# Sliding-window attention rebuilt on split F32R operands, with transposes deferred into later products and the tensor engine kept in program order

A Trainium2 kernel in Tile, reviewed for correctness before it was run.

## The reference

~~~python
import jax, jax.numpy as jnp
from jax import lax
import numpy as np
D_MODEL = 2048
BATCH = 1
SEQ = 256
DEPTH = 1
RET_HEADS = 8
RET_QK_DIM = 128
RET_V_DIM = 256
RET_CHUNK = 128
RET_ROPE_BASE = 10000.0
SWA_Q_HEADS = 32
SWA_KV_HEADS = 8
SWA_HEAD_DIM = 64
SWA_WINDOW = 128
SWA_BLOCK = 128
D_FF = 5632
NORM_EPS = 1e-6
NEG_INF = -1e30
RET_QK_W = RET_HEADS * RET_QK_DIM
RET_V_W = RET_HEADS * RET_V_DIM
SWA_Q_W = SWA_Q_HEADS * SWA_HEAD_DIM
SWA_KV_W = SWA_KV_HEADS * SWA_HEAD_DIM
IN_SIZES = [RET_QK_W, RET_QK_W, RET_V_W, RET_V_W, SWA_Q_W, SWA_KV_W, SWA_KV_W, D_MODEL, D_MODEL]
IN_WIDTH = sum(IN_SIZES)
IN_SPLITS = [int(v) for v in np.cumsum(IN_SIZES)[:-1]]
N_MOD = 9
kernel_name = 'hybrid_retention_swa_macaron_adaln'
def rms_norm(x, gain):
    xf = x.astype(jnp.float32)
    y = xf * lax.rsqrt(jnp.mean(xf * xf, axis=-1, keepdims=True) + NORM_EPS)
    return (y * gain.astype(jnp.float32)).astype(x.dtype)
def modulate(h, shift, scale):
    return h * (1.0 + scale[:, None, :]) + shift[:, None, :]
def swiglu(h, w_gu, w_down):
    gate, up = jnp.split(h @ w_gu, 2, axis=-1)
    return (jax.nn.silu(gate) * up) @ w_down
def rotary(t, pos):
    half = t.shape[-1] // 2
    inv_freq = 1.0 / (RET_ROPE_BASE ** (jnp.arange(half, dtype=jnp.float32) / half))
    ang = pos[:, None] * inv_freq[None, :]
    cos = jnp.cos(ang)[None, :, None, :]
    sin = jnp.sin(ang)[None, :, None, :]
    t1, t2 = t[..., :half], t[..., half:]
    return jnp.concatenate([t1 * cos - t2 * sin, t2 * cos + t1 * sin], axis=-1)
def retention_chunkwise(q, k, v):
    b, s, h, dk = q.shape
    dv = v.shape[-1]
    C = RET_CHUNK
    n = s // C
    log_gamma = jnp.log(1.0 - 2.0 ** (-5.0 - jnp.arange(h, dtype=jnp.float32)))
    idx = jnp.arange(C, dtype=jnp.float32)
    diff = idx[:, None] - idx[None, :]
    intra_decay = jnp.where(diff[None] >= 0,
                            jnp.exp(log_gamma[:, None, None] * jnp.maximum(diff, 0.0)[None]), 0.0)
    k = k * (dk ** -0.5)
    qc = q.reshape(b, n, C, h, dk)
    kc = k.reshape(b, n, C, h, dk)
    vc = v.reshape(b, n, C, h, dv)
    scores = jnp.einsum('bnqhd,bnkhd->bnhqk', qc, kc) * intra_decay[None, None]
    intra = jnp.einsum('bnhqk,bnkhe->bnqhe', scores, vc)
    k_decay = jnp.exp(log_gamma[None, :] * (C - 1.0 - idx[:, None]))
    chunk_kv = jnp.einsum('bnkhd,kh,bnkhe->nbhde', kc, k_decay, vc)
    chunk_decay = jnp.exp(log_gamma * C)[None, :, None, None]
    def step(state, kv):
        return chunk_decay * state + kv, state
    _, prev = lax.scan(step, jnp.zeros((b, h, dk, dv), jnp.float32), chunk_kv)
    q_decay = jnp.exp(log_gamma[None, :] * (idx[:, None] + 1.0))
    cross = jnp.einsum('bnqhd,nbhde->bnqhe', qc, prev) * q_decay[None, None, :, :, None]
    return (intra + cross).reshape(b, s, h, dv)
def swa_with_sinks(q, k, v, sinks):
    b, s, hq, d = q.shape
    hkv = k.shape[2]
    g = hq // hkv
    L = SWA_BLOCK
    n = s // L
    qb = q.reshape(b, n, L, hkv, g, d)
    def band(t):
        tp = jnp.pad(t, ((0, 0), (L, 0), (0, 0), (0, 0)))
        prev = tp[:, :s].reshape(b, n, L, hkv, d)
        cur = t.reshape(b, n, L, hkv, d)
        return jnp.concatenate([prev, cur], axis=2)
    kb, vb = band(k), band(v)
    logits = jnp.einsum('bnqhgd,bnkhd->bnhgqk', qb, kb).astype(jnp.float32) * (d ** -0.5)
    iq = jnp.arange(L)[:, None]
    ik = jnp.arange(2 * L)[None, :]
    rel = iq + L - ik
    blk = jnp.arange(n)[:, None, None]
    valid = (rel >= 0)[None] & (rel < SWA_WINDOW)[None] & (blk * L - L + ik[None] >= 0)
    logits = jnp.where(valid[None, :, None, None], logits, NEG_INF)
    sink = jnp.broadcast_to(sinks.reshape(hkv, g).astype(jnp.float32)[None, None, :, :, None, None],
                            logits.shape[:-1] + (1,))
    probs = jax.nn.softmax(jnp.concatenate([logits, sink], axis=-1), axis=-1)[..., :-1]
    out = jnp.einsum('bnhgqk,bnkhd->bnqhgd', probs.astype(v.dtype), vb)
    return out.reshape(b, s, hq * d)
def token_mixing(h, w_in, w_ret_branch, w_swa_branch, w_out, sinks):
    b, s, _ = h.shape
    rq, rk, rv, rg, sq, sk, sv, gl_ret, gl_swa = jnp.split(h @ w_in, IN_SPLITS, axis=-1)
    pos = jnp.arange(s, dtype=jnp.float32)
    rq = rotary(rq.reshape(b, s, RET_HEADS, RET_QK_DIM).astype(jnp.float32), pos)
    rk = rotary(rk.reshape(b, s, RET_HEADS, RET_QK_DIM).astype(jnp.float32), pos)
    rv = rv.reshape(b, s, RET_HEADS, RET_V_DIM).astype(jnp.float32)
    ro = retention_chunkwise(rq, rk, rv)
    ro = ro * lax.rsqrt(jnp.mean(ro * ro, axis=-1, keepdims=True) + NORM_EPS)
    ro = (jax.nn.silu(rg.astype(jnp.float32)) * ro.reshape(b, s, RET_V_W)).astype(h.dtype)
    y_ret = ro @ w_ret_branch
    so = swa_with_sinks(sq.reshape(b, s, SWA_Q_HEADS, SWA_HEAD_DIM),
                        sk.reshape(b, s, SWA_KV_HEADS, SWA_HEAD_DIM),
                        sv.reshape(b, s, SWA_KV_HEADS, SWA_HEAD_DIM), sinks)
    y_swa = so @ w_swa_branch
    merged = jax.nn.sigmoid(gl_ret) * y_ret + jax.nn.sigmoid(gl_swa) * y_swa
    return merged @ w_out
def setup_inputs(seed: int = 0) -> dict:
    key = jax.random.key(seed)
    ks = jax.random.split(key, 18)
    f32 = jnp.float32
    D = D_MODEL
    def nrm(k, shape, scale):
        return jax.random.normal(k, shape, f32) * scale
    return {
        'x': nrm(ks[0], (BATCH, SEQ, D), 1.0),
        'c': nrm(ks[1], (BATCH, D), 1.0),
        'w_ada': nrm(ks[2], (DEPTH, D, N_MOD * D), 0.5 * D ** -0.5),
        'b_ada': nrm(ks[3], (DEPTH, N_MOD * D), 0.01),
        'norm_ffn1': 1.0 + nrm(ks[4], (DEPTH, D), 0.02),
        'w_ffn1_gu': nrm(ks[5], (DEPTH, D, 2 * D_FF), D ** -0.5),
        'w_ffn1_down': nrm(ks[6], (DEPTH, D_FF, D), D_FF ** -0.5),
        'norm_mix': 1.0 + nrm(ks[7], (DEPTH, D), 0.02),
        'w_in': nrm(ks[8], (DEPTH, D, IN_WIDTH), D ** -0.5),
        'w_ret_branch': nrm(ks[9], (DEPTH, RET_V_W, D), RET_V_W ** -0.5),
        'w_swa_branch': nrm(ks[10], (DEPTH, SWA_Q_W, D), SWA_Q_W ** -0.5),
        'w_out': nrm(ks[11], (DEPTH, D, D), D ** -0.5),
        'sinks': nrm(ks[12], (DEPTH, SWA_Q_HEADS), 1.0),
        'norm_ffn2': 1.0 + nrm(ks[13], (DEPTH, D), 0.02),
        'w_ffn2_gu': nrm(ks[14], (DEPTH, D, 2 * D_FF), D ** -0.5),
        'w_ffn2_down': nrm(ks[15], (DEPTH, D_FF, D), D_FF ** -0.5),
        'norm_final': 1.0 + nrm(ks[16], (D,), 0.02),
    }
def reference(x, c, w_ada, b_ada, norm_ffn1, w_ffn1_gu, w_ffn1_down, norm_mix, w_in,
              w_ret_branch, w_swa_branch, w_out, sinks, norm_ffn2, w_ffn2_gu, w_ffn2_down,
              norm_final):
    b = x.shape[0]
    c_act = jax.nn.silu(c)
    for l in range(DEPTH):
        mod = (c_act @ w_ada[l] + b_ada[l]).reshape(b, N_MOD, D_MODEL)
        h = modulate(rms_norm(x, norm_ffn1[l]), mod[:, 0], mod[:, 1])
        x = x + 0.5 * mod[:, 2][:, None, :] * swiglu(h, w_ffn1_gu[l], w_ffn1_down[l])
        h = modulate(rms_norm(x, norm_mix[l]), mod[:, 3], mod[:, 4])
        x = x + mod[:, 5][:, None, :] * token_mixing(h, w_in[l], w_ret_branch[l], w_swa_branch[l],
                                                      w_out[l], sinks[l])
        h = modulate(rms_norm(x, norm_ffn2[l]), mod[:, 6], mod[:, 7])
        x = x + 0.5 * mod[:, 8][:, None, :] * swiglu(h, w_ffn2_gu[l], w_ffn2_down[l])
    return rms_norm(x, norm_final)
_drawn_inputs = setup_inputs
def setup_inputs(seed=0):
    import zlib
    import numpy as np
    out = dict(_drawn_inputs(seed))
    spreads = {}
    factors = {'b_ada': 6.85,
     'norm_ffn1': 8.0,
     'norm_mix': 8.0,
     'sinks': 64.0,
     'norm_ffn2': 21.86,
     'norm_final': 8.57}
    for name, (base, spread) in spreads.items():
        noise = np.random.default_rng([zlib.crc32(name.encode()), seed]).standard_normal(out[name].shape)
        drawn = base * np.exp(spread * noise) if base else spread * noise
        out[name] = __import__('jax').numpy.asarray(drawn.astype(out[name].dtype))
    for name, factor in factors.items():
        out[name] = (out[name] * factor).astype(out[name].dtype)
    return out
~~~

## The kernel before

This version passed the check below.

Parts that the change does not touch are left out, as marked.

~~~python
from contextlib import ExitStack
import numpy as np
import concourse.bass as bass
import concourse.tile as tile
from concourse import mybir
from concourse._compat import with_exitstack
F32 = mybir.dt.float32
F32R = mybir.dt.float32r
AF = mybir.ActivationFunctionType
ALU = mybir.AluOpType
AX = mybir.AxisListType
PSUM = bass.MemoryType.PSUM
P = 128
S = 256
D = 2048
DFF = 5632
NT = S // P
KD = D // P
KF = DFF // P
CH = 512
KB = 4
EPS = 1e-6
RAWS = 4
EARLY = 6
RH, RDK, RDV = 8, 128, 256
QH, KVH, HD = 32, 8, 64
O_RQ, O_RK, O_RV, O_RG = 0, 1024, 2048, 4096
O_SQ, O_SK, O_SV, O_GR, O_GS = 6144, 8192, 8704, 9216, 11264
C_ID = 0
C_COS = C_ID + P
C_SIN = C_COS + NT * 64
C_MASK = C_SIN + NT * 64
C_DEC = C_MASK + 3 * P
C_END = C_DEC + RH * 2 * P
def constants():
# ... lines 36 to 42 left out
    causal = np.where(i[None, :] <= i[:, None], 0.0, -1e30).astype(f)
    before = np.where(i[None, :] > i[:, None], 0.0, -1e30).astype(f)
    lg = np.log(1.0 - 2.0 ** (-5.0 - np.arange(RH, dtype=np.float64)))
    dq = i[None, :] - i[:, None]
    dec = np.zeros((P, RH, 2, P))
    for h in range(RH):
        dec[:, h, 0] = np.where(dq >= 0, np.exp(lg[h] * np.maximum(dq, 0)), 0.0)
        dec[:, h, 1] = np.exp(lg[h] * (dq + P))
    dec *= RDK**-0.5
    return np.ascontiguousarray(
        np.concatenate(
            [
                np.eye(P),
                cos.transpose(1, 0, 2).reshape(P, -1),
                sin.transpose(1, 0, 2).reshape(P, -1),
                causal,
                before,
                causal,
                dec.reshape(P, -1),
            ],
            axis=1,
        ).astype(f)
    )
@with_exitstack
def layer_kernel(
    ctx: ExitStack,
    tc: tile.TileContext,
    x,
# ... lines 71 to 85 left out
    norm_final,
    consts,
    out,
):
    nc = tc.nc
    ctx.enter_context(tc.manual_schedule(engines={mybir.EngineType.SP}))
    b_ada = b_ada[0]
    one = ctx.enter_context(tc.tile_pool(name="one", bufs=1))
    raws = ctx.enter_context(tc.tile_pool(name="raws", bufs=RAWS))
    wsp = ctx.enter_context(tc.tile_pool(name="wsp", bufs=3))
    asp = ctx.enter_context(tc.tile_pool(name="asp", bufs=2))
    slots = ctx.enter_context(tc.tile_pool(name="slots", bufs=4))
    tmp = ctx.enter_context(tc.tile_pool(name="tmp", bufs=5))
    two = ctx.enter_context(tc.tile_pool(name="two", bufs=2))
    psa = ctx.enter_context(tc.tile_pool(name="psa", bufs=4, space=PSUM))
    psm = ctx.enter_context(tc.tile_pool(name="psm", bufs=2, space=PSUM))
    psd = ctx.enter_context(tc.tile_pool(name="psd", bufs=2, space=PSUM))
    uid = [0]
    def nm(s):
        uid[0] += 1
        return f"{s}_{uid[0]}"
    def acc_bank():
        return psa.tile([P, CH], F32, tag="acc", name=nm("pa"))
    def bank():
        return psm.tile([P, CH], F32, tag="ps", name=nm("ps"))
    def side_bank():
        return psd.tile([P, CH], F32, tag="pd", name=nm("pd"))
    def t512():
        return tmp.tile([P, CH], F32, tag="t512", name=nm("t"))
    def a512():
        return t512()
    def slot():
        return slots.tile([P, KD * S], F32, tag="slot", name=nm("slot"))
    def small(n, tag):
        return two.tile([P, n], F32, tag=tag, name=nm(tag))
    small_c = one.tile([P, C_DEC], F32, tag="small_c", name="small_c")
    ident = small_c[:, C_ID : C_ID + P]
    c_row = one.tile([P, D], F32, tag="row", name="c_row")[0:1, :]
# ... lines 124 to 134 left out
    x_sb = one.tile([P, NT, D], F32, tag="x", name="x_sb")
    eps = one.tile([P, 1], F32, tag="eps", name="eps")
# ... lines 137 to 139 left out
    sink_b = one.tile([P, QH], F32, tag="sink", name="sink_b")
    cact = one.tile([P, D], F32, tag="cact", name="cact")
# ... lines 142 to 145 left out
    gains = one.tile([P, 3, KD], F32, tag="gains", name="gains")
    bcols = one.tile([P, 9, KD], F32, tag="bcols", name="bcols")
# ... lines 148 to 160 left out
    modc = one.tile([P, 9, KD], F32, tag="modc", name="modc")
    AQ = 4
# ... lines 163 to 179 left out
    def ada_sums():
        return two.tile([P, KD, AQ], F32, tag="sums", name=nm("sums"))
# ... lines 182 to 187 left out
    def raw_row():
        raw = raws.tile([P, KB, CH], F32, tag="raw", name=nm("raw"))
# ... lines 190 to 197 left out
    def conditioning(outputs, place, ahead):
        tiles = [(m, k) for m, _, _ in outputs for k in range(KD)]
        held = {}
        step = 0
        for m, gain, row in outputs:
            sums = ada_sums()
            for k in range(KD):
                for q in range(AQ):
                    for i in range(step // AQ, min((step + ahead) // AQ + 1, len(tiles))):
                        if i not in held:
                            held[i] = place()
                            ada_load(*tiles[i], held[i])
                    ada_pass(k, held[step // AQ], sums, q)
                    step += 1
                    if k == KD - 1 and q == AQ - 1:
                        ada_end(m, slice(0, KD), sums, gain)
                        if row is not None:
                            gate_out(m, row)
                    yield
    def gate_out(m, row):
        ps = bank()
        nc.tensor.transpose(ps[:KD, :P], modc[:, m, :], ident)
        flat = t512()[:KD, :P]
        nc.scalar.mul(flat, ps[:KD, :P], row)
        nc.gpsimd.dma_start(gate_d[m // 3].rearrange("(k p) -> k p", p=P), flat)
    def gate_row():
        return one.tile([P, D], F32, tag="row", name=nm("row"))
    gate_d = [tc.dram_tile([D], F32, name=f"gate_d{i}") for i in range(3)]
    def gate_load(row, m):
        nc.gpsimd.dma_start(row, gate_d[m // 3][None, :].broadcast_to([P, D]))
    pace = {"steps": iter(()), "rate": 0.0, "due": 0.0}
    def set_pace(outputs, halves, place, ahead, idle=0):
        assert next(pace["steps"], None) is None
        pace["steps"] = conditioning(outputs, place, ahead)
        pace["rate"] = len(outputs) * KD * AQ / (halves - idle)
        pace["due"] = -idle * pace["rate"]
    def tick():
        pace["due"] += pace["rate"]
        while pace["due"] >= 1.0:
            pace["due"] -= 1.0
            next(pace["steps"], None)
    side = []
    def step():
        while side:
            try:
                next(side[0])
                break
            except StopIteration:
                side.pop(0)
    def load(w, kb, c0):
        raw = raws.tile([P, KB, CH], F32, tag="raw", name=nm("raw"))
        nc.sync.dma_start(
            raw,
            w[kb * KB * P : (kb + 1) * KB * P, c0 : c0 + CH].rearrange(
                "(k p) n -> p k n", p=P
            ),
        )
        return raw
    def products(banks, ah, al, wh, wl, starts, ends, halves=range(NT)):
        n = ah.shape[1]
        for j in range(n):
            first, last = starts and j == 0, ends and j == n - 1
            for t in halves:
                ts = slice(t * P, (t + 1) * P)
                ps = banks[t]
                nc.tensor.matmul(ps, ah[:, j, ts], wh[:, j, :], start=first, stop=False)
                nc.tensor.matmul(ps, al[:, j, ts], wh[:, j, :], start=False, stop=False)
                nc.tensor.matmul(ps, ah[:, j, ts], wl[:, j, :], start=False, stop=last)
    def split(pool, tag, src, n, hi_engine="act"):
        k = src.shape[1]
        hi = pool.tile([P, 2, n], F32R, tag=tag + "h", name=nm(tag + "h"))[:, :k, :]
        lo = pool.tile([P, 2, n], F32R, tag=tag + "l", name=nm(tag + "l"))[:, :k, :]
        nc.scalar.copy(hi, src)
        nc.vector.tensor_sub(lo, src, hi.bitcast(F32))
        return hi, lo
    def pair_tile():
        return asp.tile([P, 2, CH], F32, tag="a", name=nm("a"))
    class Held:
        def __init__(self):
            self.hi = one.tile([P, KD, S], F32R, tag="hh", name=nm("hh"))
            self.lo = one.tile([P, KD, S], F32R, tag="hl", name=nm("hl"))
        def pair(self, k2):
            return self.hi[:, 2 * k2 : 2 * k2 + 2, :], self.lo[:, 2 * k2 : 2 * k2 + 2, :]
    class Whole:
        def __init__(self, tiles):
            self.tiles = tiles
        def pair(self, k2, home=None):
            t = self.tiles[k2 * 2 // KD]
            j = (2 * k2) % KD
            v = t.rearrange("p (k s) -> p k s", s=S)[:, j : j + 2, :]
            if home is None:
                home = pair_tile()
            hi, lo = (
                home[:, i].rearrange("p (k s) -> p k s", k=2).bitcast(F32R) for i in range(2)
            )
            nc.scalar.copy(hi, v)
            nc.vector.tensor_sub(lo, v, hi.bitcast(F32))
            return hi, lo
    def gemm_part(act, w, col0s, banks, kb, KT, ready=None):
        pairs = [act.pair(kb * 2 + h) for h in range(2)]
        for i, c0 in enumerate(col0s):
            raw = load(w, kb, c0) if ready is None else None
            for h in range(2):
                if ready is None:
                    wh, wl = split(wsp, "w", raw[:, 2 * h : 2 * h + 2, :], CH)
                else:
                    wh, wl = ready[h].hi, ready[h].lo
                ah, al = pairs[h]
                products(
                    banks[i], ah, al, wh, wl, kb + h == 0, kb * KB + 2 * h + 2 == KT
                )
                tick()
    def gemm(act, w, col0s, KT=KD, ready=None):
        banks = [[acc_bank() for _ in range(NT)] for _ in col0s]
        for kb in range(KT // KB):
            gemm_part(act, w, col0s, banks, kb, KT, ready if kb == 0 else None)
            step()
        return banks
    def home_tile():
        return slots.tile([P, 2, KD * P], F32R, tag="slot", name=nm("home"))
    def weight(w, kb, c0, home=None):
        raw = load(w, kb, c0)
        def part(h):
            src = raw[:, 2 * h : 2 * h + 2, :]
            if home is None:
                return split(wsp, "w", src, CH)
            hi, lo = (
                home[:, i].rearrange("p (k n) -> p k n", n=CH)[:, 2 * h : 2 * h + 2, :]
                for i in range(2)
            )
            nc.scalar.copy(hi, src)
            nc.vector.tensor_sub(lo, src, hi.bitcast(F32))
            return hi, lo
        return part
    class Piece:
        def __init__(self, raw, h, home=None, at=0):
            self.src = raw[:, 2 * h : 2 * h + 2, :]
            if home is None:
                self.hi = wsp.tile([P, 2, CH], F32R, tag="wh", name=nm("wh"))
                self.lo = wsp.tile([P, 2, CH], F32R, tag="wl", name=nm("wl"))
            else:
                self.hi, self.lo = (
                    home[:, i].rearrange("p (k n) -> p k n", n=CH)[:, 2 * at : 2 * at + 2, :]
                    for i in range(2)
                )
        def cast(self):
            nc.scalar.copy(self.hi, self.src)
        def rest(self):
            nc.vector.tensor_sub(self.lo, self.src, self.hi.bitcast(F32))
        def both(self):
            self.cast()
            self.rest()
            return self
    def transpose_to(dest, src_of, n, ps=None):
        ps = ps or bank()
        for j in range(n):
            nc.tensor.transpose(ps[:, j * P : (j + 1) * P], src_of(j), ident)
        nc.any.tensor_copy(dest, ps[:, : n * P])
    def rsqrt(v, n):
        r = small(n, f"rs{n}")
        q = small(n, f"rq{n}")
        nc.scalar.activation(r, v, AF.Sqrt)
        nc.vector.reciprocal(r, r)
        nc.vector.tensor_mul(q, r, r)
        nc.vector.tensor_mul(q, q, v)
        nc.vector.tensor_scalar(
            out=q, in0=q, scalar1=-0.5, scalar2=1.5, op0=ALU.mult, op1=ALU.add
        )
        nc.vector.tensor_mul(r, r, q)
        return r
    def square_sum(dest, src):
        nc.scalar.activation(side_bank(), src, AF.Square, accum_out=dest)
    def root_table():
        nc.scalar.activation(small(1, "root"), eps, AF.Sqrt)
    def inv_rms(ssq, t):
# ... lines 373 to 376 left out
        nc.vector.tensor_reduce(
            out=s, in_=ssq[:, t * 4 : (t + 1) * 4], axis=AX.X, op=ALU.add
        )
        nc.scalar.activation(r, s, AF.Sqrt, bias=eps, scale=1.0 / D)
        nc.vector.tensor_scalar(
            out=v, in0=s, scalar1=1.0 / D, scalar2=EPS, op0=ALU.mult, op1=ALU.add
        )
        nc.vector.reciprocal(r, r)
        nc.vector.scalar_tensor_tensor(
            out=q, in0=v, scalar=r, in1=r, op0=ALU.mult, op1=ALU.mult
        )
        nc.vector.tensor_scalar(
            out=q, in0=q, scalar1=-0.5, scalar2=1.5, op0=ALU.mult, op1=ALU.add
        )
        nc.vector.tensor_mul(r, r, q)
        return r
    def modulated(held, k, src, m_shift, act=False):
        h = t512()[:, :S]
        scale = modc[:, m_shift + 1, k : k + 1]
        shift = modc[:, m_shift, k : k + 1]
# ... lines 397 to 415 left out
    class Block:
# ... lines 417 to 419 left out
        def modulate(self):
            m = self.m_shift
            for j in range(KB):
# ... lines 423 to 425 left out
                shift = modc[:, m, k : k + 1]
                src = self.pss[j // 2][:, j % 2 * P : (j % 2 + 1) * P]
                if j < 2:
                    nc.scalar.activation(
                        self.h[:, js], src, AF.Identity, bias=shift, scale=scale
                    )
                else:
                    nc.vector.tensor_scalar(
                        out=self.h[:, js], in0=src, scalar1=scale, scalar2=shift,
                        op0=ALU.mult, op1=ALU.add,
                    )
            h4 = self.h.rearrange("p (k s) -> p k s", s=P)
            at = slice(self.kb * KB, (self.kb + 1) * KB), slice(self.t * P, (self.t + 1) * P)
            self.h4, self.hi, self.lo = h4, self.held.hi[:, at[0], at[1]], self.held.lo[:, at[0], at[1]]
            nc.scalar.copy(self.hi, h4)
            return self
        def rest(self):
            nc.vector.tensor_sub(self.lo, self.h4, self.hi.bitcast(F32))
    def add_gated(bank, t, c0, gate, ssq):
        y = t512()
        xs = x_sb[:, t, c0 : c0 + CH]
        nc.vector.tensor_mul(y, bank, gate[:, c0 : c0 + CH])
        nc.vector.tensor_add(xs, xs, y)
        ci = c0 // CH
        square_sum(ssq[:, t * 4 + ci : t * 4 + ci + 1], xs)
    def swiglu_up(banks_g, banks_u, tiles, ci, parts=None):
        k0 = ci * KB
        dest = tiles[k0 // KD].rearrange("p (k s) -> p k s", s=S)
        kk = k0 % KD
        for t in range(NT):
            s = t512()
            g, u = banks_g[t], banks_u[t]
            if parts is not None:
                nc.vector.tensor_add(s, g, parts[0][t])
                nc.vector.tensor_add(parts[1][t], u, parts[1][t])
                g, u = s, parts[1][t]
            nc.scalar.activation(s, g, AF.Silu)
            nc.vector.tensor_mul(s, s, u)
            transpose_to(
                dest[:, kk : kk + KB, t * P : (t + 1) * P],
                lambda j: s[:, j * P : (j + 1) * P],
                KB,
            )
    def ffn_up(held, w, tiles, first, bg=None, ready=None):
        for ci in range(first, DFF // CH):
            bg = bg or gemm(held, w, [ci * CH])[0]
            bu = gemm(held, w, [DFF + ci * CH], ready=ready)[0]
            swiglu_up(bg, bu, tiles, ci)
            bg = ready = None
    ORDERED = {mybir.EngineType.PE, mybir.EngineType.DVE, mybir.EngineType.Activation}
    def down_product(act, w, gate, KT, before, after):
        ssq = small(NT * 4, "ssq")
        banks = gemm(act, w, [0, CH], KT=KT)
# ... lines 479 to 482 left out
        banks = [[acc_bank() for _ in range(NT)] for _ in c0s]
        nb = KT // KB
        for kb in range(nb - 3):
            gemm_part(act, w, c0s, banks, kb, KT)
        with tc.manual_schedule(engines=ORDERED):
            a, b = nb - 2, nb - 1
            home = home_tile().rearrange("p i (h n) -> p (i h) n", h=2)
            pairs, late = {}, {}
            def late_product(t, kb, h):
                piece = late[kb, h]
                products(
                    banks[1], *pairs[kb][h], piece.hi, piece.lo,
                    kb + h == 0, kb == b and h == 1, [t],
                )
            def late_pieces(kb):
# ... lines 498 to 541 left out
    def into_norm(m_shift, w, c0, c1):
        held = Held()
        banks = []
        parts, ready = {}, []
        def before():
            raw, place = load(w, 0, c0), home_tile()
            for h in range(2):
# ... lines 549 to 553 left out
        def after(ssq, add, tail):
            def run(t, kb, hs):
                terms = []
                for of_lo in (0, 1):
# ... lines 558 to 703 left out
    def load_blocks(n, ks):
        raw = raws.tile([P, KB, CH], F32, tag="raw", name=nm("raw"))
# ... lines 706 to 710 left out
        return raw
    def visit(n, ks, raw, ends, step=2):
        starts = n not in banks
        if starts:
            banks[n] = [acc_bank() for _ in range(NT)]
        for a in range(0, len(ks), step):
# ... lines 717 to 719 left out
            products(
# ... lines 721 to 725 left out
                starts and a == 0,
                b == len(ks) and ends,
            )
    def to_parts(n):
        for p, b in zip(part_of(n), banks.pop(n)):
            if n in moved:
                nc.vector.tensor_add(p, p, b)
            else:
                nc.scalar.copy(p, b)
        moved.add(n)
    for _ in group(groups[0]):
        pass
    for g, ks in enumerate(groups):
        final = g == len(groups) - 1
        order = chunks if g % 2 == 0 else chunks[::-1]
        coming = iter(()) if final else group(groups[g + 1])
        due = 0 if final else 2 * len(groups[g + 1])
        stay = () if final else order[-2:]
        for i, n in enumerate(order):
            visit(n, ks, load_blocks(n, ks), n not in stay)
            last = len(order) - 2
            for _ in range((i + 1) * due // last - i * due // last if i < last else i == last):
                next(coming, None)
            if n in stay:
                continue
            if not final:
                to_parts(n)
            elif n % 2:
                swiglu_up(
                    banks.pop(n - 1), banks.pop(n), tiles, n // 2, (part_of(n - 1), part_of(n))
                )
    gate = gate_row()
    tiles.append(slot())
    place = two_rows()
    set_pace([(2, None, 0.5), (4, 1, None), (3, None, None)], 154, place, AQ)
    ffn_up(held, gu, tiles, EARLY)
    gate_load(gate, 2)
    wi = w_in[0]
    held, head, ready, *calls = into_norm(3, wi, O_SK, O_SV)
    down_product(Whole(tiles), dn, gate, KF, *calls)
    dec = one.tile([P, D], F32, tag="row", name="dec")
    nc.gpsimd.dma_start(dec, consts[:, C_DEC:])
    set_pace([(7, 2, None), (6, None, None), (5, None, 1.0)], 262, raw_row, 2, 8)
    def in_chunk(c0, ready=None):
        return gemm(held, wi, [c0], ready=ready)[0]
    nc.gpsimd.dma_start(small_c[:, C_COS:], consts[:, C_COS:C_DEC])
    nc.gpsimd.dma_start(sink_b, sinks.broadcast_to([P, QH]))
    x_d = tc.dram_tile([P, NT, D], F32, name="x_d")
    for t in range(NT):
        nc.gpsimd.dma_start(x_d[:, t, :], x_sb[:, t, :])
    skt = one.tile([P, NT, D], F32, tag="x", name="skt").rearrange(
        "p i (h s) -> p i h s", h=KVH
    )
    VW = HD + KVH * P
    b = in_chunk(O_SV, ready)
    for t in range(NT):
        for g in range(2):
            kd = t512()
            nc.vector.tensor_copy(
                kd.rearrange("p (h a d) -> p h a d", h=4, a=2),
                head[t][:, g * 256 : (g + 1) * 256]
                .rearrange("p (h d) -> p h d", h=4)[:, :, None, :]
                .broadcast_to([P, 4, 2, HD]),
            )
            ps = bank()
            for j in range(4):
                js = slice(j * P, (j + 1) * P)
                nc.tensor.transpose(ps[:, js], kd[:, js], ident)
            for i in range(2):
                hs = slice(i * HD, (i + 1) * HD)
                nc.any.tensor_copy(
                    skt[hs, i, g * 4 : g * 4 + 4, t * P : (t + 1) * P],
                    ps[hs].rearrange("p (h s) -> p h s", h=4),
                )
    nc.vector.memset(skt[HD:, 0], 0.0)
    nc.vector.memset(skt[:HD, 1], 0.0)
    sv = slot()[:, : NT * VW].rearrange("p (t n) -> p t n", t=NT)
    nc.vector.memset(sv, 0.0)
    for t in range(NT):
        nc.any.tensor_copy(
            sv[:, t, HD:].rearrange("p (h d) -> p h d", h=KVH)[:, :, :HD],
            b[t].rearrange("p (h d) -> p h d", h=KVH),
        )
    qo = slot().rearrange("p (k s) -> p k s", s=S)
    mask = small_c[:, C_MASK : C_MASK + 3 * P]
    def window_weights(pair):
        kv = pair // 2
        lg = pair_tile()[:, :, : 3 * P]
        for i in range(2):
            ps = side_bank()
            nc.tensor.matmul(
                ps[:, :P], qo[:, pair, :P], skt[:, i, kv, :P], start=True, stop=True
            )
            nc.tensor.matmul(
                ps[:, P : 3 * P], qo[:, pair, P:], skt[:, i, kv, :], start=True, stop=True
            )
            nc.vector.scalar_tensor_tensor(
                out=lg[:, i, :],
                in0=ps[:, : 3 * P],
                scalar=HD**-0.5,
                in1=mask,
                op0=ALU.mult,
                op1=ALU.add,
            )
        mx = small(4, "mx")
        m2 = mx.rearrange("p (t i) -> p t i", t=2)
        nc.vector.tensor_reduce(out=m2[:, 0, :], in_=lg[:, :, :P], axis=AX.X, op=ALU.max)
        nc.vector.tensor_reduce(out=m2[:, 1, :], in_=lg[:, :, P:], axis=AX.X, op=ALU.max)
        sb = sink_b[:, 2 * pair : 2 * pair + 2]
        nc.vector.tensor_tensor(
            out=m2, in0=m2, in1=sb[:, None, :].broadcast_to([P, 2, 2]), op=ALU.max
        )
        ng = small(4, "ng")
        nc.vector.tensor_scalar(out=ng, in0=mx, scalar1=-1.0, scalar2=None, op0=ALU.mult)
        se = small(4, "se")
        nc.vector.tensor_tensor(
            out=se.rearrange("p (t i) -> p t i", t=2),
            in0=ng.rearrange("p (t i) -> p t i", t=2),
            in1=sb[:, None, :].broadcast_to([P, 2, 2]),
            op=ALU.add,
        )
        nc.scalar.activation(se, se, AF.Exp)
        sm = small(4, "sm")
        for t in range(2):
            for i in range(2):
                seg = lg[:, i, :P] if t == 0 else lg[:, i, P:]
                z = 2 * t + i
                nc.scalar.activation(
                    seg, seg, AF.Exp, bias=ng[:, z : z + 1], accum_out=sm[:, z : z + 1]
                )
        nc.vector.tensor_add(sm, sm, se)
        nc.vector.reciprocal(sm, sm)
        for t in range(2):
            for i in range(2):
                seg = lg[:, i, :P] if t == 0 else lg[:, i, P:]
                z = 2 * t + i
                nc.vector.tensor_scalar(
                    out=seg, in0=seg, scalar1=sm[:, z : z + 1], scalar2=None, op0=ALU.mult
                )
        return lg
    def window_values(pair, lg):
        kv = pair // 2
        prs = []
        for i in range(2):
            pr = a512()
            transpose_to(
                pr[:, : 3 * P], lambda j: lg[:, i, j * P : (j + 1) * P], 3, side_bank()
            )
            prs.append(pr)
        po = side_bank()
        for i, pr in enumerate(prs):
            vs = slice(kv * P + (1 - i) * HD, kv * P + (1 - i) * HD + P)
            first, last = i == 0, i == 1
            nc.tensor.matmul(po[:, :P], sv[:, 0, vs], pr[:, :P], start=first, stop=last)
        for i, pr in enumerate(prs):
            vs = slice(kv * P + (1 - i) * HD, kv * P + (1 - i) * HD + P)
            first, last = i == 0, i == 1
            nc.tensor.matmul(
                po[:, P:S], sv[:, 0, vs], pr[:, P : 2 * P], start=first, stop=False
            )
            nc.tensor.matmul(
                po[:, P:S], sv[:, 1, vs], pr[:, 2 * P : 3 * P], start=False, stop=last
            )
        nc.any.tensor_copy(qo[:, pair, :], po[:, :S])
    before = []
    def window(pair):
        lg = window_weights(pair)
        yield
        if before:
            window_values(*before.pop())
        before.append((pair, lg))
        if pair == QH // 2 - 1:
            yield
            window_values(*before.pop())
        yield
    for ci in range(4):
        b = in_chunk(O_SQ + ci * CH)
        for t in range(NT):
            u = t512()
            nc.any.tensor_copy(u, b[t])
            transpose_to(
                qo[:, ci * 4 : ci * 4 + 4, t * P : (t + 1) * P],
                lambda j: u[:, j * P : (j + 1) * P],
                4,
            )
        side += [window(pair) for pair in range(ci * 4, ci * 4 + 4)]
    qk = slot().rearrange("p (a h s) -> p a h s", a=2, h=RH)
    for a, off in ((0, O_RQ), (1, O_RK)):
        for ci in range(2):
            b = in_chunk(off + ci * CH)
            for t in range(NT):
                u = t512()
                v = t512()
                p4 = b[t].rearrange("p (h a d) -> p h a d", h=4, a=2)
                u4 = u.rearrange("p (h a d) -> p h a d", h=4, a=2)
                v4 = v.rearrange("p (h a d) -> p h a d", h=4, a=2)
# ... lines 922 to 928 left out
                for i in range(2):
                    nc.vector.tensor_mul(
                        v4[:, :, i, :],
                        p4[:, :, 1 - i, :],
                        sin[:, None, :].broadcast_to([P, 4, 64]),
                    )
                nc.vector.tensor_sub(u4[:, :, 0, :], u4[:, :, 0, :], v4[:, :, 0, :])
                nc.vector.tensor_add(u4[:, :, 1, :], u4[:, :, 1, :], v4[:, :, 1, :])
                transpose_to(
                    qk[:, a, ci * 4 : ci * 4 + 4, t * P : (t + 1) * P],
                    lambda j: u[:, j * P : (j + 1) * P],
                    4,
                )
    vo = slot().rearrange("p (t n) -> p t n", t=NT)
    def retention(h):
        ps = side_bank()
        nc.tensor.matmul(
            ps[:, :S], qk[:, 1, h, :P], qk[:, 0, h, :], start=True, stop=True
        )
        nc.tensor.matmul(
            ps[:, S : S + P], qk[:, 1, h, P:], qk[:, 0, h, P:], start=True, stop=True
        )
        sc = a512()
        dh = dec[:, h * S : (h + 1) * S]
        nc.vector.tensor_mul(sc[:, :S], ps[:, :S], dh)
        nc.vector.tensor_mul(sc[:, S : S + P], ps[:, S : S + P], dh[:, :P])
        yield
        hv = slice(h * RDV, (h + 1) * RDV)
        po = side_bank()
        nc.tensor.matmul(po[:, :RDV], sc[:, :P], vo[:, 0, hv], start=True, stop=True)
        nc.tensor.matmul(po[:, RDV:], sc[:, P:S], vo[:, 0, hv], start=True, stop=False)
        nc.tensor.matmul(
            po[:, RDV:], sc[:, S : S + P], vo[:, 1, hv], start=False, stop=True
        )
        v = small(NT, "rvar")
        junk = a512()
        for t in range(NT):
            nc.scalar.activation(
                junk[:, t * RDV : (t + 1) * RDV],
                po[:, t * RDV : (t + 1) * RDV],
                AF.Square,
                accum_out=v[:, t : t + 1],
            )
        nc.vector.tensor_scalar(
            out=v, in0=v, scalar1=1.0 / RDV, scalar2=EPS, op0=ALU.mult, op1=ALU.add
        )
        r = rsqrt(v, NT)
        for t in range(NT):
            nc.vector.tensor_scalar(
                out=vo[:, t, hv],
                in0=po[:, t * RDV : (t + 1) * RDV],
                scalar1=r[:, t : t + 1],
                scalar2=None,
                op0=ALU.mult,
            )
        yield
    for ci in range(4):
        b = in_chunk(O_RV + ci * CH)
        for t in range(NT):
            nc.any.tensor_copy(vo[:, t, ci * CH : (ci + 1) * CH], b[t])
        side += [retention(h) for h in (2 * ci, 2 * ci + 1)]
    def gates(p):
        sg = slot().rearrange("p (g i t n) -> p g i t n", g=2, i=2, t=NT)
        for g, off in ((0, O_GR), (1, O_GS)):
            for i in range(2):
                b = in_chunk(off + (2 * p + i) * CH)
                for t in range(NT):
                    nc.scalar.activation(sg[:, g, i, t, :], b[t], AF.Sigmoid)
        return sg
    first = gates(0)
    while side:
        step()
    rot = slot().rearrange("p (k s) -> p k s", s=S)
    for ci in range(4):
        b = in_chunk(O_RG + ci * CH)
        for t in range(NT):
            u = t512()
            nc.scalar.activation(u, b[t], AF.Silu)
            nc.vector.tensor_mul(u, u, vo[:, t, ci * CH : (ci + 1) * CH])
            transpose_to(
                rot[:, ci * 4 : ci * 4 + 4, t * P : (t + 1) * P],
                lambda j: u[:, j * P : (j + 1) * P],
                4,
            )
    gate = gate_row()
    mt = slot().rearrange("p (k s) -> p k s", s=S)
    a_ret = Whole([rot.rearrange("p k s -> p (k s)")])
    a_swa = Whole([qo.rearrange("p k s -> p (k s)")])
    for p in range(2):
        sg = first if p == 0 else gates(p)
        c0s = [(2 * p + i) * CH for i in range(2)]
        for g, a, w in ((1, a_swa, w_swa_branch), (0, a_ret, w_ret_branch)):
# ... lines 1021 to 1023 left out
                    nc.vector.tensor_mul(sg[:, g, i, t, :], sg[:, g, i, t, :], banks[i][t])
        for i in range(2):
            for t in range(NT):
                m = sg[:, 0, i, t, :]
                nc.vector.tensor_add(m, m, sg[:, 1, i, t, :])
                k0 = (2 * p + i) * KB
                transpose_to(
                    mt[:, k0 : k0 + KB, t * P : (t + 1) * P],
                    lambda j: m[:, j * P : (j + 1) * P],
                    KB,
                )
    gate_load(gate, 5)
    x_sb = one.tile([P, NT, D], F32, tag="x", name="x_sb")
    for t in range(NT):
        nc.gpsimd.dma_start(x_sb[:, t, :], x_d[:, t, :])
    a_m = Whole([mt.rearrange("p k s -> p (k s)")])
    held, head, ready, *calls = into_norm(6, w_ffn2_gu[0], 0, DFF)
    down_product(a_m, w_out[0], gate, KD, *calls)
    gate = gate_row()
    tiles = [slot() for _ in range(3)]
    set_pace([(8, None, 0.5)], 160, raw_row, 2, 8)
    ffn_up(held, w_ffn2_gu[0], tiles, 0, head, ready)
    gf = one.tile([P, KD * S], F32, tag="hh", name="gf")[:, :D]
    nc.gpsimd.dma_start(gf, norm_final[None, :].broadcast_to([P, D]))
    gate_load(gate, 8)
    def final(ssq, add, tail):
        for t in range(NT):
            o = [t512() for _ in range(4)]
            def scaled(ci):
                cs = slice(ci * CH, (ci + 1) * CH)
                nc.vector.tensor_mul(o[ci], x_sb[:, t, cs], gf[:, cs])
            for ci in range(3):
# ... lines 1056 to 1062 left out
            for ci in range(4):
                if ci != 1:
                    nc.vector.tensor_scalar(
                        out=o[ci], in0=o[ci], scalar1=r, scalar2=None, op0=ALU.mult
                    )
                else:
                    nc.scalar.mul(o[ci], o[ci], r)
                nc.sync.dma_start(out[0, t * P : (t + 1) * P, ci * CH : (ci + 1) * CH], o[ci])
    down_product(Whole(tiles), w_ffn2_down[0], gate, KF, lambda: (), final)
_INS = [
    "x",
# ... lines 1074 to 1090 left out
_OUTS = [((1, S, D), "float32")]
def kernel(**inputs):
# ... lines 1093 to 1102 left out
    for name, v in given.items():
        a = _np.ascontiguousarray(v)
        arrays[f"in_{name}_dram"] = a
        args.append(
            nc.dram_tensor(
# ... lines 1108 to 1110 left out
    for i, (shape, dtype) in enumerate(_OUTS):
        dt = _mybir.dt.from_np(_np.dtype(dtype))
        args.append(nc.dram_tensor(f"out_{i}_dram", shape, dt, kind="ExternalOutput").ap())
# ... lines 1114 to 1119 left out
~~~

## The change

The window attention moves from plain fp32 matmuls to F32R high/low pairs. Keys are duplicated over both partition halves, each query head holds its high part on one half and its low part on the other, and each value block packs high and low side by side, so one matmul covers two terms. Transposes and window stages are put off by a counted number of half-products, through `later` and a finer-grained `step`, so that the tensor engine does not wait on copies. The tensor engine runs in written order over this phase, and the conditioning work starts later to leave room.

~~~diff
--- before.py
+++ after.py
@@ -1,5 +1,6 @@
 from contextlib import ExitStack
+from functools import partial
 import numpy as np
 import concourse.bass as bass
 import concourse.tile as tile
 from concourse import mybir
@@ -54,10 +55,10 @@
             [
                 np.eye(P),
                 cos.transpose(1, 0, 2).reshape(P, -1),
                 sin.transpose(1, 0, 2).reshape(P, -1),
+                before,
                 causal,
-                before,
                 causal,
                 dec.reshape(P, -1),
             ],
             axis=1,
@@ -235,10 +236,17 @@
         pace["due"] += pace["rate"]
         while pace["due"] >= 1.0:
             pace["due"] -= 1.0
             next(pace["steps"], None)
-    side = []
+    side, put_off = [], []
+    def later(steps, fn):
+        put_off.append([steps, fn])
     def step():
+        for item in list(put_off):
+            item[0] -= 1
+            if item[0] <= 0:
+                put_off.remove(item)
+                item[1]()
         while side:
             try:
                 next(side[0])
                 break
@@ -306,13 +314,13 @@
                 products(
                     banks[i], ah, al, wh, wl, kb + h == 0, kb * KB + 2 * h + 2 == KT
                 )
                 tick()
+                step()
     def gemm(act, w, col0s, KT=KD, ready=None):
         banks = [[acc_bank() for _ in range(NT)] for _ in col0s]
         for kb in range(KT // KB):
             gemm_part(act, w, col0s, banks, kb, KT, ready if kb == 0 else None)
-            step()
         return banks
     def home_tile():
         return slots.tile([P, 2, KD * P], F32R, tag="slot", name=nm("home"))
     def weight(w, kb, c0, home=None):
@@ -347,12 +355,13 @@
         def both(self):
             self.cast()
             self.rest()
             return self
-    def transpose_to(dest, src_of, n, ps=None):
-        ps = ps or bank()
+    def transpose_to(dest, src, n):
+        ps = bank()
         for j in range(n):
-            nc.tensor.transpose(ps[:, j * P : (j + 1) * P], src_of(j), ident)
+            js = slice(j * P, (j + 1) * P)
+            nc.tensor.transpose(ps[:, js], src[:, js], ident)
         nc.any.tensor_copy(dest, ps[:, : n * P])
     def rsqrt(v, n):
         r = small(n, f"rs{n}")
         q = small(n, f"rq{n}")
@@ -462,9 +471,9 @@
             nc.scalar.activation(s, g, AF.Silu)
             nc.vector.tensor_mul(s, s, u)
             transpose_to(
                 dest[:, kk : kk + KB, t * P : (t + 1) * P],
-                lambda j: s[:, j * P : (j + 1) * P],
+                s,
                 KB,
             )
     def ffn_up(held, w, tiles, first, bg=None, ready=None):
         for ci in range(first, DFF // CH):
@@ -762,23 +771,30 @@
     gate_load(gate, 2)
     wi = w_in[0]
     held, head, ready, *calls = into_norm(3, wi, O_SK, O_SV)
     down_product(Whole(tiles), dn, gate, KF, *calls)
-    dec = one.tile([P, D], F32, tag="row", name="dec")
-    nc.gpsimd.dma_start(dec, consts[:, C_DEC:])
-    set_pace([(7, 2, None), (6, None, None), (5, None, 1.0)], 262, raw_row, 2, 8)
+    set_pace([(7, 2, None), (6, None, None), (5, None, 1.0)], 262, raw_row, 2, 72)
     def in_chunk(c0, ready=None):
         return gemm(held, wi, [c0], ready=ready)[0]
     nc.gpsimd.dma_start(small_c[:, C_COS:], consts[:, C_COS:C_DEC])
     nc.gpsimd.dma_start(sink_b, sinks.broadcast_to([P, QH]))
     x_d = tc.dram_tile([P, NT, D], F32, name="x_d")
     for t in range(NT):
         nc.gpsimd.dma_start(x_d[:, t, :], x_sb[:, t, :])
-    skt = one.tile([P, NT, D], F32, tag="x", name="skt").rearrange(
-        "p i (h s) -> p i h s", h=KVH
+    in_order = ctx.enter_context(ExitStack())
+    in_order.enter_context(
+        tc.manual_schedule(engines={mybir.EngineType.PE, mybir.EngineType.SP})
     )
-    VW = HD + KVH * P
-    b = in_chunk(O_SV, ready)
+    keys = one.tile([P, 2, KVH, S], F32R, tag="x", name="keys")
+    def keys_turned(t, g, kd):
+        ps = bank()
+        for j in range(4):
+            js = slice(j * P, (j + 1) * P)
+            nc.tensor.transpose(ps[:, js], kd[:, js], ident)
+        hi, lo = (keys[:, i, g * 4 : g * 4 + 4, t * P : (t + 1) * P] for i in range(2))
+        p4 = ps.rearrange("p (h s) -> p h s", h=4)
+        nc.scalar.copy(hi, p4)
+        nc.vector.tensor_sub(lo, p4, hi.bitcast(F32))
     for t in range(NT):
         for g in range(2):
             kd = t512()
             nc.vector.tensor_copy(
@@ -786,40 +802,43 @@
                 head[t][:, g * 256 : (g + 1) * 256]
                 .rearrange("p (h d) -> p h d", h=4)[:, :, None, :]
                 .broadcast_to([P, 4, 2, HD]),
             )
-            ps = bank()
-            for j in range(4):
-                js = slice(j * P, (j + 1) * P)
-                nc.tensor.transpose(ps[:, js], kd[:, js], ident)
-            for i in range(2):
-                hs = slice(i * HD, (i + 1) * HD)
-                nc.any.tensor_copy(
-                    skt[hs, i, g * 4 : g * 4 + 4, t * P : (t + 1) * P],
-                    ps[hs].rearrange("p (h s) -> p h s", h=4),
-                )
-    nc.vector.memset(skt[HD:, 0], 0.0)
-    nc.vector.memset(skt[:HD, 1], 0.0)
-    sv = slot()[:, : NT * VW].rearrange("p (t n) -> p t n", t=NT)
-    nc.vector.memset(sv, 0.0)
+            later(2 * t + g + 2, partial(keys_turned, t, g, kd))
+    b = in_chunk(O_SV, ready)
+    spare = slots.tile([P, KD * S], F32R, tag="slot", name=nm("spare"))
+    sv = spare[:, : KD * P].rearrange("p (t h i d) -> p t h i d", t=NT, h=KVH, i=2)
     for t in range(NT):
-        nc.any.tensor_copy(
-            sv[:, t, HD:].rearrange("p (h d) -> p h d", h=KVH)[:, :, :HD],
-            b[t].rearrange("p (h d) -> p h d", h=KVH),
-        )
+        v8 = b[t].rearrange("p (h d) -> p h d", h=KVH)
+        nc.scalar.copy(sv[:, t, :, 0, :], v8)
+        nc.vector.tensor_sub(sv[:, t, :, 1, :], v8, sv[:, t, :, 0, :].bitcast(F32))
     qo = slot().rearrange("p (k s) -> p k s", s=S)
+    wt = slots.tile([P, KD * S], F32R, tag="slot", name=nm("wt"))
+    weights_of = [
+        wt[:, i * 3 * CH : (i + 1) * 3 * CH].rearrange("p (z n) -> p z n", n=CH)
+        for i in range(2)
+    ]
+    more = one.tile([P, D], F32R, tag="row", name="more")
+    queries = [
+        v.rearrange("p (j a s) -> p j a s", j=4, a=2) for v in (spare[:, KD * P :], more)
+    ]
     mask = small_c[:, C_MASK : C_MASK + 3 * P]
+    segs = (slice(S, 3 * P), slice(0, S))
     def window_weights(pair):
         kv = pair // 2
         lg = pair_tile()[:, :, : 3 * P]
         for i in range(2):
             ps = side_bank()
-            nc.tensor.matmul(
-                ps[:, :P], qo[:, pair, :P], skt[:, i, kv, :P], start=True, stop=True
-            )
-            nc.tensor.matmul(
-                ps[:, P : 3 * P], qo[:, pair, P:], skt[:, i, kv, :], start=True, stop=True
-            )
+            qs = queries[pair // 4 % 2][:, pair % 4, i, :]
+            for t in (1, 0):
+                for n in range(2):
+                    nc.tensor.matmul(
+                        ps[:, segs[t]],
+                        qs[:, t * P : (t + 1) * P],
+                        keys[:, n, kv, : (t + 1) * P],
+                        start=n == 0,
+                        stop=n == 1,
+                    )
             nc.vector.scalar_tensor_tensor(
                 out=lg[:, i, :],
                 in0=ps[:, : 3 * P],
                 scalar=HD**-0.5,
@@ -828,10 +847,12 @@
                 op1=ALU.add,
             )
         mx = small(4, "mx")
         m2 = mx.rearrange("p (t i) -> p t i", t=2)
-        nc.vector.tensor_reduce(out=m2[:, 0, :], in_=lg[:, :, :P], axis=AX.X, op=ALU.max)
-        nc.vector.tensor_reduce(out=m2[:, 1, :], in_=lg[:, :, P:], axis=AX.X, op=ALU.max)
+        for t in range(NT):
+            nc.vector.tensor_reduce(
+                out=m2[:, t, :], in_=lg[:, :, segs[t]], axis=AX.X, op=ALU.max
+            )
         sb = sink_b[:, 2 * pair : 2 * pair + 2]
         nc.vector.tensor_tensor(
             out=m2, in0=m2, in1=sb[:, None, :].broadcast_to([P, 2, 2]), op=ALU.max
         )
@@ -845,71 +866,96 @@
             op=ALU.add,
         )
         nc.scalar.activation(se, se, AF.Exp)
         sm = small(4, "sm")
-        for t in range(2):
+        for t in range(NT):
             for i in range(2):
-                seg = lg[:, i, :P] if t == 0 else lg[:, i, P:]
+                seg = lg[:, i, segs[t]]
                 z = 2 * t + i
                 nc.scalar.activation(
                     seg, seg, AF.Exp, bias=ng[:, z : z + 1], accum_out=sm[:, z : z + 1]
                 )
         nc.vector.tensor_add(sm, sm, se)
         nc.vector.reciprocal(sm, sm)
-        for t in range(2):
+        for t in range(NT):
             for i in range(2):
-                seg = lg[:, i, :P] if t == 0 else lg[:, i, P:]
+                seg = lg[:, i, segs[t]]
                 z = 2 * t + i
-                nc.vector.tensor_scalar(
-                    out=seg, in0=seg, scalar1=sm[:, z : z + 1], scalar2=None, op0=ALU.mult
+                nc.scalar.mul(seg, seg, sm[:, z : z + 1])
+        return lg
+    def window_turn(pair, lg):
+        at = slice(pair % 2 * S, (pair % 2 + 1) * S)
+        for zs in ((0, 1), (2,)):
+            ps = bank()
+            n = len(zs) * S
+            for m, z in enumerate(zs):
+                for i in range(2):
+                    js = slice((2 * m + i) * P, (2 * m + i + 1) * P)
+                    nc.tensor.transpose(ps[:, js], lg[:, i, z * P : (z + 1) * P], ident)
+            p2 = ps[:, :n].rearrange("p (z n) -> p z n", n=S)
+            hi, lo = (w[:, zs[0] : zs[-1] + 1, at] for w in weights_of)
+            nc.scalar.copy(hi, p2)
+            nc.vector.tensor_sub(lo, p2, hi.bitcast(F32))
+    def window_values(kv):
+        for t, zs in ((0, ((0, 2),)), (1, ((0, 0), (1, 1)))):
+            po = side_bank()
+            for kt, z in zs:
+                st = sv[:, kt, kv].rearrange("p i d -> p (i d)")
+                for i in range(2):
+                    nc.tensor.matmul(
+                        po,
+                        st,
+                        weights_of[i][:, z, :],
+                        start=z != 1 and i == 0,
+                        stop=z != 0 and i == 1,
+                    )
+            y = t512()
+            nc.scalar.copy(y, po)
+            p4, y4 = (v.rearrange("p (j a s) -> p j a s", j=2, a=2) for v in (po, y))
+            for a in range(2):
+                here, there = (slice(c * HD, (c + 1) * HD) for c in (a, 1 - a))
+                nc.vector.tensor_add(
+                    qo[here, 2 * kv : 2 * kv + 2, t * P : (t + 1) * P],
+                    p4[there, :, a, :],
+                    y4[here, :, a, :],
                 )
-        return lg
-    def window_values(pair, lg):
-        kv = pair // 2
-        prs = []
-        for i in range(2):
-            pr = a512()
-            transpose_to(
-                pr[:, : 3 * P], lambda j: lg[:, i, j * P : (j + 1) * P], 3, side_bank()
-            )
-            prs.append(pr)
-        po = side_bank()
-        for i, pr in enumerate(prs):
-            vs = slice(kv * P + (1 - i) * HD, kv * P + (1 - i) * HD + P)
-            first, last = i == 0, i == 1
-            nc.tensor.matmul(po[:, :P], sv[:, 0, vs], pr[:, :P], start=first, stop=last)
-        for i, pr in enumerate(prs):
-            vs = slice(kv * P + (1 - i) * HD, kv * P + (1 - i) * HD + P)
-            first, last = i == 0, i == 1
-            nc.tensor.matmul(
-                po[:, P:S], sv[:, 0, vs], pr[:, P : 2 * P], start=first, stop=False
-            )
-            nc.tensor.matmul(
-                po[:, P:S], sv[:, 1, vs], pr[:, 2 * P : 3 * P], start=False, stop=last
-            )
-        nc.any.tensor_copy(qo[:, pair, :], po[:, :S])
     before = []
     def window(pair):
         lg = window_weights(pair)
         yield
-        if before:
-            window_values(*before.pop())
-        before.append((pair, lg))
-        if pair == QH // 2 - 1:
-            yield
-            window_values(*before.pop())
-        yield
+        for _ in range(1 + (pair == QH // 2 - 1)):
+            if before:
+                done, held_lg = before.pop()
+                window_turn(done, held_lg)
+                yield
+                if done % 2:
+                    window_values(done // 2)
+                yield
+            if not before:
+                before.append((pair, lg))
+    def queries_turned(ci, t, u):
+        ps = bank()
+        for j in range(4):
+            js = slice(j * P, (j + 1) * P)
+            nc.tensor.transpose(ps[:, js], u[:, js], ident)
+        q4 = queries[ci % 2]
+        p4 = ps.rearrange("p (j s) -> p j s", j=4)
+        for a in range(2):
+            here, there = (slice(c * HD, (c + 1) * HD) for c in (a, 1 - a))
+            hi = q4[here, :, a, t * P : (t + 1) * P]
+            nc.scalar.copy(hi, p4[here])
+            nc.vector.tensor_sub(
+                q4[there, :, a, t * P : (t + 1) * P], p4[here], hi.bitcast(F32)
+            )
+    def windows(ci):
+        side.extend(window(pair) for pair in range(ci * 4, ci * 4 + 4))
     for ci in range(4):
         b = in_chunk(O_SQ + ci * CH)
         for t in range(NT):
             u = t512()
             nc.any.tensor_copy(u, b[t])
-            transpose_to(
-                qo[:, ci * 4 : ci * 4 + 4, t * P : (t + 1) * P],
-                lambda j: u[:, j * P : (j + 1) * P],
-                4,
-            )
-        side += [window(pair) for pair in range(ci * 4, ci * 4 + 4)]
+            later(1 + t, partial(queries_turned, ci, t, u))
+        later(3, partial(windows, ci))
     qk = slot().rearrange("p (a h s) -> p a h s", a=2, h=RH)
     for a, off in ((0, O_RQ), (1, O_RK)):
         for ci in range(2):
             b = in_chunk(off + ci * CH)
@@ -933,13 +979,21 @@
                         sin[:, None, :].broadcast_to([P, 4, 64]),
                     )
                 nc.vector.tensor_sub(u4[:, :, 0, :], u4[:, :, 0, :], v4[:, :, 0, :])
                 nc.vector.tensor_add(u4[:, :, 1, :], u4[:, :, 1, :], v4[:, :, 1, :])
-                transpose_to(
-                    qk[:, a, ci * 4 : ci * 4 + 4, t * P : (t + 1) * P],
-                    lambda j: u[:, j * P : (j + 1) * P],
-                    4,
+                later(
+                    4 + t,
+                    partial(
+                        transpose_to,
+                        qk[:, a, ci * 4 : ci * 4 + 4, t * P : (t + 1) * P],
+                        u,
+                        4,
+                    ),
                 )
+    while side:
+        step()
+    dec = one.tile([P, D], F32, tag="row", name="dec")
+    nc.gpsimd.dma_start(dec, consts[:, C_DEC:])
     vo = slot().rearrange("p (t n) -> p t n", t=NT)
     def retention(h):
         ps = side_bank()
         nc.tensor.matmul(
@@ -951,8 +1005,9 @@
         sc = a512()
         dh = dec[:, h * S : (h + 1) * S]
         nc.vector.tensor_mul(sc[:, :S], ps[:, :S], dh)
         nc.vector.tensor_mul(sc[:, S : S + P], ps[:, S : S + P], dh[:, :P])
+        yield
         yield
         hv = slice(h * RDV, (h + 1) * RDV)
         po = side_bank()
         nc.tensor.matmul(po[:, :RDV], sc[:, :P], vo[:, 0, hv], start=True, stop=True)
@@ -980,8 +1035,9 @@
                 scalar1=r[:, t : t + 1],
                 scalar2=None,
                 op0=ALU.mult,
             )
+        yield
         yield
     for ci in range(4):
         b = in_chunk(O_RV + ci * CH)
         for t in range(NT):
@@ -1004,12 +1060,13 @@
         for t in range(NT):
             u = t512()
             nc.scalar.activation(u, b[t], AF.Silu)
             nc.vector.tensor_mul(u, u, vo[:, t, ci * CH : (ci + 1) * CH])
-            transpose_to(
-                rot[:, ci * 4 : ci * 4 + 4, t * P : (t + 1) * P],
-                lambda j: u[:, j * P : (j + 1) * P],
-                4,
+            later(
+                2 + t,
+                partial(
+                    transpose_to, rot[:, ci * 4 : ci * 4 + 4, t * P : (t + 1) * P], u, 4
+                ),
             )
     gate = gate_row()
     mt = slot().rearrange("p (k s) -> p k s", s=S)
     a_ret = Whole([rot.rearrange("p k s -> p (k s)")])
@@ -1026,13 +1083,13 @@
             for t in range(NT):
                 m = sg[:, 0, i, t, :]
                 nc.vector.tensor_add(m, m, sg[:, 1, i, t, :])
                 k0 = (2 * p + i) * KB
-                transpose_to(
-                    mt[:, k0 : k0 + KB, t * P : (t + 1) * P],
-                    lambda j: m[:, j * P : (j + 1) * P],
-                    KB,
+                later(
+                    2 * p + NT * i + t,
+                    partial(transpose_to, mt[:, k0 : k0 + KB, t * P : (t + 1) * P], m, KB),
                 )
+    in_order.close()
     gate_load(gate, 5)
     x_sb = one.tile([P, NT, D], F32, tag="x", name="x_sb")
     for t in range(NT):
         nc.gpsimd.dma_start(x_sb[:, t, :], x_d[:, t, :])
~~~

## The check

The check is the build for the chip, then a run in the instruction-level simulator with its race detector on. The run must end, and the outputs must be finite and agree with the reference within bounds. The ways it can end:

A. it passes
B. a data race: two accesses to the same memory (SBUF, PSUM or DRAM) that nothing orders, a PSUM bank conflict among them
C. a semaphore race: a wait that different increments can meet, or an increment or clear that is not ordered with a wait and can change what the wait sees
D. deadlock or hang: instructions wait on each other for ever, whether the build finds the cycle, the simulator stops, or the run times out
E. NaN or inf turns up in an output or on the way
F. wrong values: finite, but they differ from the reference by more than the check allows
G. a read of memory that was never written or still holds another tile's data, or an access out of bounds
H. the build refuses the kernel: no space, an operand or instruction that the hardware rules do not allow, or a check of the builder such as low-precision accumulation
I. the chip stops the program with an error

## The review, before the run

**Deferred work against the data it needs.** `step()` now runs once per half, so `in_chunk` makes 8 steps. Number the steps from the first SQ chunk.
- Queries for `ci` are turned at steps 8ci+9 and 8ci+10, and its windows are queued at 8ci+11.
- A window takes three steps: `window_weights(0)` at 11, (1) at 12, (2) at 15, (3) at 18, (7) at 30.
- `queries[0]` is rewritten at 25, after pair 3 read it at 18. `queries[1]` is rewritten at 33, after pair 7 read it at 30. This is the tightest margin, and it holds.
- Pair 15 reads at 54 and `window_values(7)` runs at 58. The QK chunks end at step 64, so the side list is empty before `dec` and `vo`.

**Window stages.** `window_turn(2k)` and `window_turn(2k+1)` both precede `window_values(k)`, and `window_turn(2k+2)` follows it. All 512 columns of each `weights_of[i][:, z, :]` are therefore written and not yet replaced. The stale `before.append((15, lg))` at the end is never consumed.

**Other deferrals.**
- Keys turn at steps 2 to 5 of the SV chunk.
- The last QK transposes run at steps 4 and 5 of the first RV chunk, before any `retention`.
- The last `rot` transposes run in the window-branch gemm, before `a_ret` is read.
- `mt` for p=1 runs at steps 2 to 5 of the `w_out` gemm. That gemm first reads k=8 after 8 steps and k=12 after 12.
- `partial` binds `u` and `m` at once, so there is no late binding.

**Slots, in code order.**
- `slot` (4): `spare`, `wt`, `qo` and `qk` are live together. `vo` is first written after `spare` and `wt` are finished. `gates(1)` is first written after step 8, when the deferred reads of `first` ended at step 3.
- `t512` (5): four `kd` at most, or two `u` plus two `v`. `y` adds one to at most two live `u`.
- `a` (2): the pending `lg` and the new one.
- `row` passes gate, `more`, `dec`, gate with no overlap. `x` passes `x_sb`, `keys`, `x_sb`.
- PSUM stays at 4+2+2 banks, and no side bank is held across a yield.

Written order satisfies every count, so fixing PE order adds no cycle.

**Pace.** There are 264 ticks before `gate_load(gate, 5)`. The 192 conditioning steps at rate 192/190 after 72 idle ticks finish by tick 262 or 263, so `gate_d` is written before it is loaded.

**Layouts.** The mask order before, causal, causal matches `segs`: columns 0 to 255 are t=1 and 256 to 383 are t=0. In `window_values`, z=2 pairs with key block 0 for t=0, and z=0,1 with blocks 0,1 for t=1. Output columns are (pair, head, token). `p4[there]` plus `y4[here]` adds the high-value and low-value halves, and each head lands on the right half of `qo`.

**Accumulation.** The t=1 group in `window_weights` is closed before the t=0 `start` clears bits. The Trainium skill's "PSUM — Partial Sum Buffer" says such a start clears bits and not data, so the finished logits survive. `start=z != 1 and i == 0` and `stop=z != 0 and i == 1` give one start and one stop per output.

**Numerics.** Logits and values each carry all four high/low products. Both matmul operands are written through F32R views.

**Least trusted place.** The partition-shifted Vector operations are new: `q4[there, ...]` from `p4[here]`, and `p4[there, :, a, :]` with `y4[here, :, a, :]`. Each has one PSUM and one SBUF tensor input. The skill's "VectorE: DVE Perf Modes" restricts two SBUF inputs starting in different quadrants, which does not arise. Starts are 0 or 64 with 64 partitions. A lesser doubt is the nested `manual_schedule` naming SP again; nesting as such was already used by `ORDERED`.

Chances: A 81%, B 2%, C 1%, D 5%, E 1%, F 4%, G 2%, H 3%, I 1%.

Forecast: A.

## The result

The version passed the check. It also gave the right result on a Trainium2 chip.

## Why

The check passed and the chip agreed, so what follows is why the code is consistent with that. No run with a part left out is shown, so every slip named below is worked out from the code and was not run.

**Two query buffers under a delayed reader.** `step()` now sits beside `tick()` in `gemm_part`, so one `in_chunk` makes eight steps. Count from the first query chunk. `later(1 + t, partial(queries_turned, ci, t, u))` fires at steps 8ci+9 and 8ci+10, and the windows join `side` at 8ci+11. Pair 0 reads its queries at step 11, pair 1 at 12, and each later pair three steps after the one before. Pair 3 reads `queries[0]` at 18, before the rewrite at 25. Pair 7 reads `queries[1]` at 30, before the rewrite at 33. One more `yield` per window, about a third more steps, would put pair 7's read behind that rewrite. Tile would then order the accesses correctly as written, and the logits would use another chunk's queries: wrong values, no race.

**The shared weight tile.** Both pairs of a key head fill `weights_of[i][:, z, :]`, at columns chosen by `pair % 2 * S`. The stages run turn(0) at 13, turn(1) at 16, `window_values(0)` at 17, turn(2) at 19. The pattern repeats, so values always see two fresh halves.

**Deferred callbacks.** `partial` binds `u` and `m` when it is made. The old `lambda j: u[...]`, if merely queued, would have looked up the loop variable later and transposed the wrong tile. The last `mt` transposes run at steps 2 to 5 of the output product, which first needs their blocks after eight steps.

**Slots and rows.** `spare`, `wt`, `qo` and `qk` fill the four slots. `vo` and `dec` need places that the windows hold. The last window ends at step 59 of 64, and `while side: step()` guards the point before `dec` and `vo`.

**PSUM groups.** In `window_weights` both matmuls of t=1 are issued before the t=0 `start`, in one bank. The Trainium skill's "PSUM — Partial Sum Buffer" says a start clears written-bits over the whole bank and leaves the data. A loop with `n` outside `t` would have cleared the bits of an open group, and its second product would have overwritten the first. Keeping the tensor engine in written order preserves this sequence.

**Layouts.** The constants moved to before, causal, causal together with `segs = (slice(S, 3 * P), slice(0, S))`. Changing only one of them would mask the wrong blocks. In `window_values`, rows 0–63 of `po` hold the high-value product and rows 64–127 the low one. `p4[there]` plus `y4[here]` adds them. The copy `y` matters: the same page says that the second of two PSUM inputs to a Vector instruction reads as zeros.

**Numerics.** Queries stack high and low over the halves, keys repeat on both halves, and the loop over `n` takes both key parts. All four terms are present, for values too.

The evidence does not settle which of these margins is needed, whether fixing the tensor engine's order is required or only faster, or how close the error comes to the bounds.

## On a chip

A simulator pass leaves open whether F32R products round the same way on the chip and whether partition-shifted Vector writes behave the same there; nothing shown says how faithful the simulator is on either. For this version the run on a Trainium2 chip gave the right result, so neither made the result wrong for the inputs used; it does not show that the rounding is the same.

## The review in hindsight

The forecast was right. The deciding step was to number the half-product steps and place every deferred action on that one line: "`queries[1]` is rewritten at 33, after pair 7 read it at 30". That closed the wrong-data route, and the same numbering closed the slot question through step 58, where the review placed `window_values(7)`, against 64.

The layout check also carried weight, since the mask order, `segs` and the key-block pairing in `window_values` had to change together, and the review matched all three.

The place named as least trusted, the partition-shifted Vector operations, turned out harmless. The review had already given one reason: each has one PSUM and one SBUF tensor input, so the two-SBUF-input rule does not apply.

One small gap is in the `t512` count. It leaves out the `flat` tile that `gate_out` takes when conditioning ends a gate. In this phase only output 5 has a row, and its conditioning ends at tick 262 or 263 of 264, after the last `u` and `y` are done with, so the conclusion stands.

## What to carry to other kernels

When work is deferred by a step count, number the steps once and place every write, read and rewrite of each reused buffer on that line; automatic ordering keeps the accesses safe but not the contents right. Check that queued callbacks bind their tiles when they are made. When a matmul group shares a PSUM bank and a 32-partition quadrant with another, confirm that the first group is closed before the second one's start, since the start clears bits over the whole bank in the quadrants it writes.
